# A change to a kernel

A Trainium2 kernel in raw Bass. Each change is traced through the code before it is run; then its result is given, and at the end why.

## The inputs

From the reference program:

~~~python
D_MODEL = 1024
BATCH = 1
SEQ = 256
DEPTH = 1
GRID_W = 64
N_META = 16
EPS = 1e-6
NA_HEADS = 8
NA_HEAD_DIM = 64
NA_WIDTH = NA_HEADS * NA_HEAD_DIM
NA_WIN_H = 8
NA_WIN_W = 16
HG_HEADS = 4
HG_DK = 128
HG_DV = 128
HG_KDIM = HG_HEADS * HG_DK
HG_VDIM = HG_HEADS * HG_DV
HG_CHUNK = 16
D_FF = 4 * D_MODEL
IN_SPLIT = (NA_WIDTH, NA_WIDTH, NA_WIDTH,
            HG_KDIM, HG_KDIM, HG_KDIM, HG_VDIM, HG_VDIM,
            D_MODEL, D_MODEL)
IN_COLS = sum(IN_SPLIT)
DEPTH_2 = 2
CHUNK = 64
POOL_WINDOWS = (2, 4, 8, 16)
POOL_GROUP = D_MODEL // 4
POOL_WIDTH = 4 * POOL_GROUP
SGU_LEN = 128
SGU_HEAD_DIM = 128
SGU_WIDTH = D_MODEL
SGU_HEADS = SGU_WIDTH // SGU_HEAD_DIM
GLA_HEADS = 4
GLA_KW = D_MODEL // 2
GLA_VW = D_MODEL
GLA_DK = GLA_KW // GLA_HEADS
GLA_DV = GLA_VW // GLA_HEADS
GLA_RANK = 16
GLA_TAU = 16.0
SB_HEAD_DIM = 128
SB_WIDTH = D_MODEL
SB_HEADS = SB_WIDTH // SB_HEAD_DIM
SB_QBLOCK = 128
EVEN_IN = sum(EVEN_SIZES)
ODD_IN = sum(ODD_SIZES)
N_ODD = DEPTH_2 // 2
def setup_inputs(seed=0):
    out = dict(first_inputs(seed))
    for name, value in second_inputs(seed + 1).items():
        if name != "x":
            out[name + "_2"] = value
    return out
def setup_inputs(seed=0):
    import zlib
    import numpy as np
    out = dict(_drawn_inputs(seed))
    spreads = {}
    factors = {'hg_norm': 3.026,
     'na_rpb': 6.484,
     'hg_lb_logits': 3.232,
     'pool_scale_2': 4.539,
     'sgu_norm_g_2': 8.0,
     'sgu_b_2': 3.517,
     'gla_gate_b_2': 7.006,
     'gla_norm_g_2': 8.0}
    for name, (base, spread) in spreads.items():
        noise = np.random.default_rng([zlib.crc32(name.encode()), seed]).standard_normal(out[name].shape)
        drawn = base * np.exp(spread * noise) if base else spread * noise
        out[name] = __import__('jax').numpy.asarray(drawn.astype(out[name].dtype))
    for name, factor in factors.items():
        out[name] = (out[name] * factor).astype(out[name].dtype)
    return out
~~~

## The kernel

This version passes the check below. Parts that the changes do not touch are left out, as marked.

~~~python
from contextlib import ExitStack
import numpy as np
import concourse.bass as bass
from concourse import mybir
F32 = mybir.dt.float32
F32R = mybir.dt.float32r
U8 = mybir.dt.uint8
ALU = mybir.AluOpType
ACT = mybir.ActivationFunctionType
AX = mybir.AxisListType
EPS = 1e-6
NRAW = 6
# ... lines 13 to 80 left out
    for n, u in enumerate(out):
        res.append(u)
        if ada and (46 <= n < 51 or 71 <= n < 122 and n % 9 in (0, 2, 3, 4, 6, 8) or 140 <= n < 147 and n % 2 == 0
                    or 158 <= n and n % 3 == 0):
            res.append(ada.pop(0))
    assert not ada
    return res
def bc(ap, dims):
    return bass.AP(ap.tensor, ap.offset, [list(ap.ap[0])] + [list(d) for d in dims])
def flat(x):
    return x.rearrange("p a b -> p (a b)")
SHARED = {"gla_act": ("la", "decay", "glr", "go_ln", "go_rs", "go_sq"),
          "gla_dve": ("gla_at", "gla_inv", "gla_keys", "gla_q", "go_copy", "go_gated", "log_a", "lr_neg", "rest", "scan"),
          "gla_pool": ("at_zero", "far_s", "gla_far", "go_normed"),
# ... lines 95 to 101 stand in the diff
          "sgu_dve": ("vn_mean", "vn_norm", "sgu_z", "zu")}
SHARE = {n: k for k, names in SHARED.items() for n in names}
class Counts:
    def __init__(self, sem):
        self.sem, self.sems, self.n, self.last, self.value, self.by = sem, {}, {}, {}, {}, {}
        self.owner, self.known = None, False
    def start(self, owner):
        self.owner = owner
    def of(self, name):
        name = SHARE.get(name, name)
        if name not in self.sems:
            self.sems[name] = self.sem("s_" + name)
        return self.sems[name]
    def up(self, name, *events):
        key = SHARE.get(name, name)
        assert self.by.setdefault(key, self.owner) == self.owner, name
        self.n[key] = self.last[name] = self.n.get(key, 0) + 1
        for ev in events:
            assert not self.known or self.value[name, ev] == self.n[key], (name, ev)
            self.value[name, ev] = self.n[key]
        return self.of(name), 1
    def at(self, name, event):
        return self.of(name), self.value[name, event] if self.known else self.value.get((name, event), 1)
# ... lines 125 to 137 left out
    def wait_ge(self, sem, value):
        if self.reached.get(sem.name, 0) < value:
            self.reached[sem.name] = value
            self.real.wait_ge(sem, value)
    def dma_start(self, *a, **k):
        return self.real.dma_start(*a, **k)
    def matmul(self, *a, **k):
        return self.real.matmul(*a, **k)
# ... lines 146 to 161 left out
    def scalar_tensor_tensor(self, *a, **k):
        return self.real.scalar_tensor_tensor(*a, **k)
# ... lines 164 to 190 left out
    def tiles(self, label, name, c0, c1, start, unit, leave, k0=0, nk=8, width=256, t0=0):
        nb, kn = width // 128, 8 if width == 128 else 4
        for i, (n, q) in enumerate(in_order((c1 - c0) // width, nk // kn, label in BY_TURNS)):
            if (label, i) in self.behind:
                self.behind.pop((label, i))()
            tiles = [t0 + nb * n + b for b in range(nb)]
            if q == 0:
                start(tiles)
            j = self.unit_of[name, k0 + kn * q, c0 + width * n]
            self.feed(j)
            unit(j, kn * q, kn, tiles)
            self.between()
            self.step()
            if kn * (q + 1) == nk:
                leave(tiles)
                self.left |= {(label, t) for t in tiles}
# ... lines 207 to 241 left out
def nothing(*a):
    pass
def build(nc, ws, par, cst, msk, xt, xk, biasd, negwd, late, bsd, wtd, crd, out):
# ... lines 245 to 248 left out
    with ExitStack() as ctx:
        def sbt(stack, name, shape, dt=F32):
            return stack.enter_context(nc.sbuf_tensor(name, shape, dt))
# ... lines 252 to 254 left out
        up, at, now = c.up, c.at, c.now
# ... lines 256 to 263 left out
        B0s = [sbt(ctx, f"B0{n}", [128, 2112], F32R) for n in "hl"]
# ... lines 265 to 277 left out
        sq = [sq0, sq1, sq2, sq3]
# ... lines 279 to 284 left out
        XU = [sbt(pxu, f"XU{n}", [128, 8, 320], F32R) for n in "hl"]
# ... lines 286 to 331 left out
        B1s = [sbt(ph2, f"B1{n}", [128, 2112], F32R) for n in "hl"]
# ... lines 333 to 371 left out
        go2 = flat(gd).rearrange("p (b k n) -> p b k n", b=2, k=8)
        pgl = ExitStack()
        gq = sbt(pgl, "gq", [128, 4, 256])
        gk = sbt(pgl, "gk", [128, 4, 256])
        gv = sbt(pgl, "gv", [128, 2, 1024])
        KI = sbt(pgl, "KI", [128, 4, 256])
        K2 = sbt(pgl, "K2", [128, 4, 128])
        K3 = sbt(pgl, "K3", [128, 4, 128])
        At = [sbt(pgl, f"At{i}", [128, 384]) for i in range(2)]
        glr = sbt(pgl, "glr", [128, 256])
        A1 = sbt(pgl, "A1", [128, 4, 256])
        A2 = sbt(pgl, "A2", [128, 4, 256])
        A3 = sbt(pgl, "A3", [128, 4, 256])
        dl = sbt(pgl, "dl", [128, 4, 4])
# ... lines 386 to 392 stand in the diff
        sbt(psb, "slpad", [128, 48])
        slp = [[sbt(psb, f"sl{n}{i}", [128, 384], F32R) for n in "hl"] for i in range(2)]
        psb.close()
        pho.close()
        ph2.close()
        banks = [ctx.enter_context(nc.psum_tensor(f"bank{i}", [128, 512], F32)) for i in range(8)]
        bank_of = {}
        def bk(*key):
            return banks[bank_of[key]] if c.known or key in bank_of else banks[0]
        AT_ONCE = ("mlp", "even", "fin", "odd")
        ALONE = ("k", "oo2", "zf", "a", "qk", "glr")
        def tile(label, t, n=256):
            if label in ALONE:
                return bk(label, t)[:, 0:n]
            return bk(label.rstrip("0123") if label[:4] == "down" else label, t // 2)[
                :, 256 * (t % 2):256 * (t % 2) + 256]
# ... lines 409 to 427 left out
        def low_at(j):
            return at("low", j)
# ... lines 430 to 501 left out
        def tensor_program(e):
# ... lines 503 to 507 left out
            w = Walk(unit_of, nothing, between)
# ... lines 509 to 524 left out
            def three(dst, a, b, first, last, low_first):
                for n, (i, j) in enumerate([(1, 0), (0, 0), (0, 1)] if low_first else [(0, 1), (0, 0), (1, 0)]):
                    m = e.matmul(dst, a[i], b[j], start=first and n == 0, stop=last and n == 2)
                return m
            def three_wide(dst, a, b, first, last, step=256):
                width = dst.shape[1]
                for n, (i, j) in enumerate([(0, 1), (0, 0), (1, 0)]):
                    for c in range(0, width, step):
                        m = e.matmul(dst[:, c:c + step], a[i], b[j][:, c:c + step], start=first and n == 0 and c == 0,
                                     stop=last and n == 2 and c + step == width)
                return m
            def two_wide(dst, a, b, first, last):
                width = dst.shape[1]
                for n in range(2):
                    for c in range(0, width, 256):
                        m = e.matmul(dst[:, c:c + 256], a, b[n][:, c:c + 256], start=first and n == 0 and c == 0,
                                     stop=last and n == 1 and c + 256 == width)
                return m
            def t_tiles(label, name, c0, c1, X, ready, freed, k0=0, nk=8, n0=0, n1=256, width=256, xk=0, t0=0,
# ... lines 544 to 550 left out
                def unit(j, q, kn, tiles):
# ... lines 552 to 555 left out
                    hi, lo = (x.rearrange("p (k n) -> p k n", n=width) for x in half(j))
# ... lines 557 to 559 left out
                    for k, b, t in todo:
# ... lines 561 to 566 left out
                        m = three(bk(label, t)[:, 0:n1 - n0], (hi[:, k, s], lo[:, k, s]),
# ... lines 568 to 572 left out
                def leave(tiles):
                    for t in tiles:
                        ring_of(t).give((label, t), *freed(t))
# ... lines 576 to 579 left out
            def t_pairs(label, name, c0, c1, X, ready, freed, ring, k0=0, t0=0, group=None, nk=8, n0=0, xk=0):
# ... lines 581 to 586 left out
                def unit(j, q, kn, tiles):
                    e.wait_ge(*low_at(j))
                    hi, lo = (x.rearrange("p (k n) -> p k n", n=256) for x in half(j))
                    for k in range(4):
                        for event in ready(xk + q + k):
                            e.wait_ge(*at(*event))
                        for b, t in enumerate(tiles):
                            s = slice(128 * b, 128 * b + 128)
                            m = three(of(tile(label, t)), (hi[:, k, s], lo[:, k, s]),
# ... lines 596 to 598 left out
                def leave(tiles):
                    if ends:
                        ring.give((base, tiles[0] // 2), *[event for t in tiles for event in freed(t)])
                w.tiles(label, name, c0, c1, start, unit, leave, k0, nk, t0=t0)
            def t_rows(label, name, c0, c1, X, ready, freed, tokens):
# ... lines 604 to 606 left out
                def unit(j, q, kn, width, col):
                    e.wait_ge(*low_at(j))
                    hi, lo = (x.rearrange("p (k n) -> p k n", n=width) for x in half(j))
                    for b, (t0, t1) in enumerate(tokens):
                        for k in range(kn):
# ... lines 612 to 614 left out
                            if t0 == META2:
                                e.wait_ge(*at("meta2", 0))
                                m = two_wide(bk(label, col, b)[0:t1 - t0, 0:width], XAh[:, q + k, t0:t1],
                                             (lo[:, k, :], hi[:, k, :]), q + k == 0, last)
                            else:
                                m = three_wide(bk(label, col, b)[0:t1 - t0, 0:width],
                                               (X[0][:, q + k, t0:t1], X[1][:, q + k, t0:t1]),
                                               (hi[:, k, :], lo[:, k, :]), q + k == 0, last,
# ... lines 623 to 626 left out
                def leave(col):
                    for b in range(len(tokens)):
                        main.give((label, col, b), *freed(b, col))
                w.rows(label, name, c0, c1, start, unit, leave)
            def square_sum(site, k, *freed):
                if k == 5 or site in AT_ONCE:
                    side.take("sums", site)
                e.wait_ge(*(at("sq_add", (site, k)) if k == 5 or site in AT_ONCE else at("sq", (site, k))))
# ... lines 635 to 656 left out
            def mean_squares():
                units.append(0)
                if len(units) == 3:
# ... lines 660 to 664 left out
                    e.matmul(ps[:, 0:272], cst_("ones"), sq[0][:, :], start=True, stop=True).then_inc(
# ... lines 666 to 832 left out
            def pool_product(n):
                j = unit_of["pool_w", 4 * n, 0]
                e.wait_ge(*low_at(j))
                hi, lo = (x.rearrange("p (k n) -> p k n", n=256) for x in half(j))
                for t in range(4 * n, 4 * n + 4):
# ... lines 838 to 840 left out
                    for k in range(2):
                        e.wait_ge(*at("p_high", 2 * g + k))
                        e.wait_ge(*at("p_low", 2 * g + k))
                        kk = 2 * (g % 2) + k
                        m = three(tile("pw", t), (hi[:, kk, s], lo[:, kk, s]),
# ... lines 846 to 955 left out
                    for n in range(2):
                        m = e.matmul(bk("glr", 0)[:, 0:258], w2[:, k, :], F0[1 - n][:, k, 0:258],
                                     start=k == 0 and n == 0, stop=k == 7 and n == 1)
                m.then_inc(*up("mm", ("glr", 0), ("unit", j)))
            def low_rank_done(tiles):
                side.give(("glr", 0), ("glr_norm", 0))
            w.behind["qk", 2] = lambda: w.tiles("glr", "odd_in", 2048, 2176, lambda tiles: side.take("glr", 0), low_rank,
                                                low_rank_done, width=128)
            first("qk", "odd_in", F0, "odd")
            sums.clear()
            t_rows("gv", "odd_in", 1024, 2048, X, X_of("odd"), lambda b, col: [("gv", (col, b))], HALVES)
            w.steps = 2
            t_tiles("gcd", "odd_in", 5136, 7184, X, X_of("odd"), lambda t: [("silu", ("gcd", t))])
            w.drain()
# ... lines 970 to 982 stand in the diff
                e.wait_ge(*at("sb_high", hh))
                e.wait_ge(*at("sb_low", hh))
                e.wait_ge(*at("neg", 0))
                hi, lo = slp[hh % 2]
                for n, part in enumerate((lo, hi)):
                    e.matmul(ps[:, 0:384], neg[:, 128:256], part[:, :], start=n == 0, stop=False)
                    m = e.matmul(ps[:, 128:256], neg[:, 0:128], part[:, 256:384], start=False,
                                 stop=n == 1)
                m.then_inc(*up("after", hh))
                side.give(("after", hh), ("sb_sum", hh))
                yield
                ps = side.take("sov", hh)
                e.wait_ge(*at("sb_w", hh))
                e.wait_ge(*at("sb_v", (p, 1)))
                e.matmul(ps[:, 0:256], vv[:, 0, 128 * j:128 * j + 128], zs[hh % 3][:, 0:256], start=True, stop=False)
                e.matmul(ps[:, 128:256], vv[:, 1, 128 * j:128 * j + 128], zs[hh % 3][:, 256:384], start=False,
                         stop=True).then_inc(*up("sov", hh))
                side.give(("sov", hh), ("yb1", hh))
# ... lines 1001 to 1009 stand in the diff
            t_tiles("oo0", "odd_out", 0, 1024, (B0h, B0l), lambda k: [("ya1_high", k), ("ya1_low", k)],
                    lambda t: [("h_oo", (0, t))])
            w.drain()
            def last_sum(k):
                for b in range(2):
                    n = slice(128 * b, 128 * b + 128)
                    if k == 5:
                        side.take("sums", ("out", b))
                        e.wait_ge(*at("sq_add", ("out", 5)))
                    else:
                        e.wait_ge(*at("sq", ("out", 6) if k == 6 else ("out", 7, b)))
                    e.matmul(bk("sums", ("out", b))[:, n], cst_("ones"), sq_of("out", 0 if k == 5 else k)[:, n],
                             start=k == 5, stop=k == 7).then_inc(*up("sums", ("out", k, b)))
            def first_six():
# ... lines 1024 to 1032 left out
        def scalar_program(e):
# ... lines 1034 to 1050 left out
            w = Walk(unit_of, feed_for, nothing)
# ... lines 1052 to 1066 left out
            def tiles(label, name, c0, c1, leave, **k):
                w.tiles(label, name, c0, c1, nothing, nothing, leave, **k)
            def tanh_of(label, t, ps, event):
                n = thr.take()
                e.wait_ge(*at("mm", (label, t)))
                e.activation(th[n][:, 0:ps.shape[1]], ps, ACT.Tanh, scale=0.5).then_inc(*up("tanh", event))
# ... lines 1073 to 1075 left out
                def leave(ts):
                    for t in ts:
                        n = tanh_of(label, t, tile(label, t), (label, t))
                        thr.give(n, ("silu", (label, t)))
                return leave
            def to(label, dst, name, event, scale=None, n=256):
                def leave(ts):
                    for t in ts:
                        e.wait_ge(*at("mm", (label, t)))
                        if scale is None:
                            e.copy(dst(t), tile(label, t, n)).then_inc(*up(name, event(t)))
                        else:
                            e.mul(dst(t), tile(label, t, n), scale(t)).then_inc(*up(name, event(t)))
                return leave
            def square(site, k, event, scale=1.0):
                n = squares.take()
                e.wait_ge(*at(*event))
                e.activation(sq[n][:, 0:256], h[:, k, 16:272], ACT.Square, scale=scale).then_inc(*up("sq", (site, k)))
# ... lines 1094 to 1102 left out
            def rsqrt(site, ps, N, after, rs=rsB):
                e.wait_ge(*at(*after))
                e.activation(lnb[:, 0:N], ps, ACT.Ln, bias=EPS, scale=1.0 / 1024).then_inc(*up("ln", site))
                e.wait_ge(*now("ln"))
                e.activation(rs[:, 0:N], lnb[:, 0:N], ACT.Exp, scale=-0.5).then_inc(*up("rs", site))
            def unnormed_high(site, dst, k, event, scale):
                e.wait_ge(*at(*event))
                e.activation(dst[:, k, 0:256], h[:, k, 16:272], ACT.Identity, scale=scale).then_inc(
                    *up("xu_high", (site, k)))
            def shift_high(dst, layer):
                e.copy(dst[:, :, 256:258], bc(adaT[:, layer, 0:8], [[1, 8], [0, 2]])).then_inc(
# ... lines 1114 to 1119 left out
            def shifted(label, t, dst, name):
                e.wait_ge(*at(label + "_scaled", t))
                e.activation(dst, dst, ACT.Identity, bias=shc[:, t:t + 1]).then_inc(*up(name, t))
            table(LN_SET)
            e.wait_ge(one["par"], 16)
            for k in range(8):
                e.wait_ge(x_sem[k // 2], 16)
                e.activation(XUh[:, k, 0:272], hK[:, k, :], ACT.Identity, scale=par_("norm_mix", k)).then_inc(
# ... lines 1128 to 1133 left out
            for k in range(8):
                e.activation((vt[k // 2 % 3] if k % 2 else sq[k // 2])[:, :], hK[:, k, :], ACT.Square).then_inc(
                    *up("sq", ("mix", k)))
# ... lines 1137 to 1155 left out
            tiles("k", "w_in", 512, 1024, nothing)
            tiles("q", "w_in", 0, 512, nothing)
# ... lines 1158 to 1195 left out
                def leave(col):
                    for b in range(3):
                        d, n = (M[0:32, :], 32) if b == 0 else (N[:, b - 1, :], 128)
                        e.wait_ge(*at("mm", (label, col, b)))
                        if b == 0:
                            e.wait_ge(*at("meta_zero", "rows"))
                        e.copy(d, bk(label, col, b)[0:n, :]).then_inc(*up(label, (col, b)))
                return leave
            def rows(label, name, c0, c1, leave):
                w.rows(label, name, c0, c1, nothing, nothing, leave)
# ... lines 1206 to 1212 left out
                def leave(ts):
                    for t in ts:
                        thr.give(tanh_of(label, t, tile(label, t, N), (label, t)), ("gates", (label, t)))
# ... lines 1216 to 1224 left out
            e.activation(flat(gna[:, 0:4, :]), crow[:, :], ACT.Tanh, scale=0.5).then_inc(*up("par", "c"))
            def recurrence():
# ... lines 1227 to 1261 left out
                for hh in range(4):
                    n = squares.take()
                    e.wait_ge(*at("ro_copy", hh))
                    e.activation(sq[n][:, 0:256], oS[hh], ACT.Square).then_inc(*up("ro_sq", hh))
# ... lines 1266 to 1270 left out
                for r in range(2):
                    v = flat((SF if r == 0 else EP)[0][:, :, :])
                    e.wait_ge(*at("ro_sum", 2 * r + 1))
                    e.activation(v, bk("rsum", r)[:, :], ACT.Ln, bias=EPS, scale=1.0 / 128).then_inc(*up("ro_ln", r))
                    e.wait_ge(*now("ro_ln"))
                    e.activation(v, v, ACT.Exp, scale=-0.5).then_inc(*up("ro_rs", r))
# ... lines 1277 to 1285 left out
            def g20(ts):
                for t in ts:
# ... lines 1288 to 1290 left out
                    dst = gna[:, t - 4, :] if t < 12 else ghg[:, t - 12, :]
                    e.wait_ge(*at("mm", ("g20", t)))
                    e.activation(dst, tile("g20", t), ACT.Tanh, scale=0.5).then_inc(*up("tanh", ("gate", t)))
            tiles("g20", "w_in", 3584, 5632, g20)
            w.steps = 2
            tiles("na", "w_na_out", 0, 1024, nothing, nk=4)
# ... lines 1297 to 1313 left out
                def leave(ts):
                    for t in ts:
                        n = thr.take()
                        e.wait_ge(*at("mm", (label, t)))
                        e.activation(th[n][:, 0:256], tile(label, t), ACT.Relu).then_inc(*up("relu", (g, t)))
                        th_at[label, t] = n
                        thr.give(n, ("u2", (g, t)))
                    for t in ts:
                        m = u_slots.take()
                        e.wait_ge(*at("relu", (g, t)))
                        e.activation(u2[m][:, :], th[th_at[label, t]][:, 0:256], ACT.Square).then_inc(
                            *up("u2", (g, t)))
                        e.wait_ge(*now("u2"))
                        e.wait_ge(*at("mm", u_end[g]))
                        e.copy(u_parts(g)[0][:, t, 0:256], u2[m][:, :]).then_inc(*up("u_high", (g, t)))
                        u_at[g, t] = m
                        u_slots.give(m, ("u_low", (g, t)))
                return leave
            def up0_out(ts):
                up_to("up0", 0)(ts)
                if ts[0] == 4:
                    e.wait_ge(*at("sums", ("mlp", 7)))
                    e.activation(lnb[:, 0:256], bk("sums", "mlp")[:, 0:256], ACT.Ln, bias=EPS,
                                 scale=1.0 / 1024).then_inc(*up("ln", "mlp"))
                    e.wait_ge(*now("ln"))
                    e.wait_ge(*at("xn", ("mix", 7)))
                    e.activation(rs2[:, :], lnb[:, 0:256], ACT.Exp, scale=-1.0).then_inc(*up("rs", "mlp"))
# ... lines 1341 to 1343 left out
                    e.activation(nfs[:, :], nfs[:, :], ACT.Exp, scale=0.5).then_inc(*up("par", "final"))
# ... lines 1345 to 1356 left out
            for g in range(4):
# ... lines 1358 to 1361 left out
                tiles(f"down{g}", "w_down", 0, 1024, down_out if g == 3 else nothing, k0=8 * g)
            def scaled_even():
                for step in range(1, 11):
                    if step == 2:
                        e.wait_ge(*at("sums", ("even", 7)))
                        e.activation(lnb[:, 0:256], bk("sums", "even")[:, 0:256], ACT.Ln, bias=EPS * EPS,
                                     scale=1.0 / 1024).then_inc(*up("ln", "even"))
                        e.wait_ge(*now("ln"))
                        e.activation(r12[:, :], lnb[:, 0:256], ACT.Exp, scale=-0.5).then_inc(*up("rs", "even"))
# ... lines 1371 to 1378 left out
            tiles("a", "even_in", 0, 1024, nothing)
# ... lines 1380 to 1388 left out
            def straight(label, dst):
                def leave(col):
                    for b in range(2):
                        e.wait_ge(*at("mm", (label, col, b)))
                        e.copy(dst(col, b), bk(label, col, b)[:, :]).then_inc(*up(label, (col, b)))
# ... lines 1394 to 1407 left out
            def ga_out(ts):
                if ts[0] == 0:
                    e.wait_ge(*at("vn_mean", 1))
                    e.activation(ss[:, :, 4:5], ss[:, :, 4:5], ACT.Ln, bias=EPS, scale=1.0 / 1024).then_inc(
                        *up("vn_rs", "ln"))
                    e.wait_ge(*now("vn_rs"))
                    e.activation(ss[:, :, 5:6], ss[:, :, 4:5], ACT.Exp, scale=-0.5).then_inc(*up("vn_rs", "rs"))
# ... lines 1415 to 1423 left out
            tiles("u", "even_in", 1024, 1536, nothing)
            pool_product(0)
            tiles("u", "even_in", 1536, 2048, nothing, t0=4)
# ... lines 1427 to 1456 left out
            def odd_first():
                a2 = [flat(wide(A2, g)) for g in range(2)]
                for step in range(1, 12):
# ... lines 1460 to 1470 left out
                    for g in range(2):
# ... lines 1472 to 1478 left out
                        if step == 9 + g:
                            e.wait_ge(*at("la", ("abs", g)))
                            e.activation(a2[g], a2[g], ACT.Exp, scale=-1.0).then_inc(*up("la", ("exp", g)))
# ... lines 1482 to 1484 left out
            def gla():
                a1, a2, a3, ki = ([flat(wide(x, g)) for g in range(2)] for x in (A1, A2, A3, KI))
                def growing(g):
                    e.wait_ge(*at("scan", g))
                    e.activation(a1[g], a3[g], ACT.Exp, scale=1.0 / 16).then_inc(*up("decay", ("up", g)))
                    e.activation(flat(wide(dl, g)),
                                 wide(A3, g).rearrange("p h (c t) -> p (h c) t", t=64)[:, :, 63:64].rearrange(
                                     "p c o -> p (c o)"), ACT.Exp, scale=1.0 / 16).then_inc(*up("decay", ("ends", g)))
                def rest_of(g):
                    e.activation(ki[g], a3[g], ACT.Exp, scale=-1.0 / 16).then_inc(*up("decay", ("down", g)))
                    e.wait_ge(*at("rest", g))
                    e.activation(a2[g], a2[g], ACT.Exp, scale=1.0 / 16).then_inc(*up("decay", ("rest", g)))
# ... lines 1497 to 1505 left out
                for hh in range(4):
# ... lines 1507 to 1509 left out
                    for v in range(2):
                        e.wait_ge(*at("go_copy", hh))
                        e.activation(sq[ns[v]][:, 0:256], oG[hh][:, 256 * v:256 * v + 256], ACT.Square).then_inc(
# ... lines 1513 to 1520 left out
                for r in range(2):
                    v = flat(wide(A1, r))
                    e.wait_ge(*at("go_sum", 2 * r + 1))
                    e.activation(v, bk("gsum", r)[:, :], ACT.Ln, bias=EPS, scale=1.0 / 256).then_inc(*up("go_ln", r))
                    e.wait_ge(*now("go_ln"))
                    e.activation(v, v, ACT.Exp, scale=-0.5).then_inc(*up("go_rs", r))
# ... lines 1527 to 1538 left out
            w.behind["qk", 2] = lambda: tiles("glr", "odd_in", 2048, 2176, nothing, width=128)
            tiles("qk", "odd_in", 0, 1024, nothing)
# ... lines 1541 to 1549 left out
            def breaking(hh):
                z, l = zs[hh % 3], sl[hh % 3]
                e.wait_ge(*at("sz", hh))
                if hh >= 3:
                    e.wait_ge(*at("sov", hh - 3))
                e.copy(z[:, :], bk("sz", hh)[:, 0:384]).then_inc(*up("sb_z", hh))
                e.wait_ge(*now("sb_z"))
                if hh >= 3:
                    e.wait_ge(*at("sb_low", hh - 3))
                e.activation(l[:, :], z[:, :], ACT.Abs).then_inc(*up("sb_s", (hh, 0)))
                e.wait_ge(*now("sb_s"))
                e.activation(l[:, :], l[:, :], ACT.Exp, scale=-1.0).then_inc(*up("sb_s", (hh, 1)))
                e.wait_ge(*now("sb_s"))
                e.activation(l[:, :], l[:, :], ACT.Ln, bias=1.0).then_inc(*up("sb_s", (hh, 2)))
                e.wait_ge(*at("sb_l", hh))
                if hh >= 2:
                    e.wait_ge(*at("after", hh - 2))
                e.copy(slp[hh % 2][0][:, :], l[:, :]).then_inc(*up("sb_high", hh))
                yield
                e.wait_ge(*at("sb_masked", hh))
                e.activation(z[:, :], z[:, :], ACT.Exp).then_inc(*up("sb_w", hh))
                yield
                late_high(hh)
                yield
            def late_high(hh):
                e.wait_ge(*at("yb1", hh))
# ... lines 1576 to 1593 stand in the diff
                tiles(f"sq{p}", "odd_in", 2064 + 256 * p, 2320 + 256 * p, sb_to(f"sq{p}", qq, "sb_q", 128 ** -0.5))
                tiles(f"sk{p}", "odd_in", 3088 + 256 * p, 3344 + 256 * p, sb_to(f"sk{p}", kk, "sb_k", 1.0))
                rows(f"sv{p}", "odd_in", 4112 + 256 * p, 4368 + 256 * p, sb_rows)
                w.side.append(in_turn(breaking(2 * p), breaking(2 * p + 1)))
            tiles("oo0", "odd_out", 0, 1024, nothing)
            w.drain()
            def oo_out(ts):
                for t in ts:
                    if t == 7:
                        n = squares.take()
                        sq_at["out", 7] = n
                        for b in range(2):
                            e.wait_ge(*at("h_oo", (1, 7, b)))
                            e.activation(sq[n][:, 128 * b:128 * b + 128], h[:, 7, 16 + 128 * b:144 + 128 * b],
                                         ACT.Square).then_inc(*up("sq", ("out", 7, b)))
                    else:
                        square("out", t, ("h_oo", (1, t)))
                        e.activation(gc[:, t, :], h[:, t, 16:272], ACT.Identity, scale=par_("final_g", t)).then_inc(
# ... lines 1612 to 1615 left out
            for b in range(2):
                n = slice(128 * b, 128 * b + 128)
                e.wait_ge(*at("sums", ("out", 7, b)))
                e.activation(lnb[:, n], bk("sums", ("out", b))[:, n], ACT.Ln, bias=EPS, scale=1.0 / 1024).then_inc(
                    *up("ln", ("out", b)))
                e.wait_ge(*now("ln"))
                e.activation(rsB[:, n], lnb[:, n], ACT.Exp, scale=-0.5).then_inc(*up("rs", ("out", b)))
        def vector_program(e):
            c.start("dve")
            feed = Feed(items)
            def feed_for(j):
                for i, u, it in feed.until(j + 1 + AHEAD):
                    if it[0] == "m":
                        e.wait_ge(*at("high", u))
                        hi, lo = half(u)
                        c = slice(512 if u == 0 else 0, 1024)
                        e.tensor_tensor(lo[:, c], slot(i)[:, c], hi[:, c].bitcast(F32), ALU.subtract).then_inc(
                            *up("low", u))
                        if it[5] == 128:
                            hi, lo = (z.rearrange("p (k n) -> p k n", n=16)[:, 1::2, :] for z in (hi, lo))
                            e.wait_ge(*now("low"))
                            e.tensor_copy(hi, lo).then_inc(*up("beside", 0))
# ... lines 1638 to 1653 left out
            w = Walk(unit_of, feed_for, nothing)
# ... lines 1655 to 1664 left out
            def low(dst, v, high, name, event):
                e.wait_ge(*at(*high))
                e.tensor_tensor(dst[1], v, dst[0].bitcast(F32), ALU.subtract).then_inc(*up(name, event))
            def unnormed_low(site, dst, k, gain):
                e.wait_ge(*at("xu_high", (site, k)))
                e.scalar_tensor_tensor(dst[1][:, k, 0:256], h[:, k, 16:272], gain, dst[0][:, k, 0:256].bitcast(F32),
                                       ALU.mult, ALU.subtract).then_inc(*up("xu_low", (site, k)))
            def shift_low(dst, layer):
                e.wait_ge(*at("shift_high", layer))
                e.tensor_tensor(dst[1][:, :, 256:258], bc(adaT[:, layer, 0:8], [[1, 8], [0, 2]]),
                                dst[0][:, :, 256:258].bitcast(F32), ALU.subtract).then_inc(*up("shift_low", layer))
            def shifted_tokens(site, layer, gain, rs, step):
                def low_of(k):
                    e.wait_ge(*at("xa_high", (site, k)))
                    e.scalar_tensor_tensor(XAl[:, k, 16:272], va[k % 3], adaT[:, layer, k:k + 1],
                                           XAh[:, k, 16:272].bitcast(F32), ALU.add, ALU.subtract).then_inc(
# ... lines 1681 to 1695 left out
            def times_norm(label, t, dst, rs):
                e.wait_ge(*at("mm", (label, t)))
                e.tensor_copy(shc[:, t:t + 1], bk(label, t)[:, 256:257])
                e.tensor_tensor(dst, bk(label, t)[:, 0:256], rs, ALU.mult).then_inc(*up(label + "_scaled", t))
# ... lines 1700 to 1702 left out
            for k in range(8):
                e.wait_ge(x_sem[k // 2], 16)
                e.wait_ge(*at("xu_high", ("mix", k)))
                e.scalar_tensor_tensor(XUl[:, k, 0:272], hK[:, k, :], par_("norm_mix", k), XUh[:, k, 0:272].bitcast(F32),
                                       ALU.mult, ALU.subtract).then_inc(*up("xu_low", ("mix", k)))
                if k == 0:
                    e.wait_ge(*at("first_high", 0))
                    hi, lo = half(0)
                    e.tensor_tensor(lo[:, 0:512], slot(0)[:, 0:512], hi[:, 0:512].bitcast(F32), ALU.subtract).then_inc(
# ... lines 1712 to 1714 left out
            for k in range(0, 8, 2):
                v = take_vt("mean", k)
                e.wait_ge(*at("sq", ("mix", k + 1)))
                e.tensor_tensor(sq[k // 2][:, :], sq[k // 2][:, :], v[:, :], ALU.add).then_inc(*up("sq_pair", k))
# ... lines 1719 to 1721 left out
                if k:
# ... lines 1723 to 1725 left out
                    e.tensor_tensor(sq[0][:, :], sq[0][:, :], sq[k // 2][:, :], ALU.add).then_inc(*up("sq_sum", k))
            def scaled():
                def low_of(k):
                    low((XAh[:, k, 0:272], XAl[:, k, 0:272]), vt_of("mix", k)[:, :], ("xa_high", ("mix", k)), "xa_low",
# ... lines 1730 to 1749 left out
            def tiles(label, name, c0, c1, leave, **k):
                w.tiles(label, name, c0, c1, nothing, nothing, leave, **k)
            def rows(label, name, c0, c1):
                w.rows(label, name, c0, c1, nothing, nothing, nothing)
            def silu(label, dst):
                def leave(ts):
                    for t in ts:
                        silu_of(label, t, dst(t), (label, t))
                return leave
            def silu_of(label, t, dst, event):
                e.wait_ge(*at("tanh", (event[0], event[1] | 1)))
                e.scalar_tensor_tensor(dst, th_of(event)[:, 0:256], 1.0, tile(label, t), ALU.add,
# ... lines 1762 to 1783 left out
            for i in (1, 2):
                e.tensor_tensor(LB[i], lb4[:, :, i - 1, :], LB[0], ALU.subtract).then_inc(*up("lb", ("diff", i)))
# ... lines 1786 to 1798 left out
            def attention():
# ... lines 1800 to 1818 left out
                for s in range(10):
# ... lines 1820 to 1834 left out
                    if s >= 2:
                        yield
                        if s % 2:
                            p = s // 2 - 1
                            e.wait_ge(*at("na_high", p))
                            e.tensor_tensor(by_eights(B0l[:, p, :]), eights(bk("pv", p)[:, 0:256]),
                                            by_eights(B0h[:, p, :].bitcast(F32)), ALU.subtract).then_inc(
# ... lines 1842 to 1845 left out
            def gates(label, d, f_, k_):
                def leave(ts):
                    o = 16 if d == 0 else 0
                    for t in ts:
                        tt = th_of((label, t))
                        e.wait_ge(*at("tanh", (label, t)))
                        e.wait_ge(*at("lb", "nkc"))
                        todo = [(f_[:, t, :], tt[:, o:o + 256], "fb", "fa"), (k_[:, t, :], tt[:, o:o + 256], "nkc", "kc")]
                        if d == 0:
                            todo += [(fm[:, 0, t, :], tt[:, 0:16], "fb", "fa"), (fm[:, 1, t, :], tt[:, 0:16], "nkc", "kc")]
                        for dst, x, by, plus in todo:
                            x = e.tensor_scalar(dst, x, lbc(by, d, t), lbc(plus, d, t), ALU.mult, ALU.add)
                        x.then_inc(*up("gates", (label, t)))
# ... lines 1859 to 1924 left out
            def hg_low(hh):
                low((B0h[:, 4 + hh, 0:256], B0l[:, 4 + hh, 0:256]), oS[hh], ("hg_high", hh), "hg_low", hh)
# ... lines 1927 to 1944 left out
            def hg_mix(ts):
# ... lines 1946 to 1954 left out
                for t in ts:
                    low((XAh[:, t, 16:272], XAl[:, t, 16:272]), gna[:, t, :], ("x2_high", t), "x2_low", t)
            tiles("hg", "w_hg_out", 0, 1024, hg_mix, nk=4)
            def add_to_h(label, name, event, scale):
                def leave(ts):
                    for t in ts:
                        ps = tile(label, t)
                        e.wait_ge(*at("mm", (label, t)))
                        e.scalar_tensor_tensor(h[:, t, 16:272], ps, scale(t), h[:, t, 16:272], ALU.mult,
                                               ALU.add).then_inc(*up(name, event(t)))
# ... lines 1965 to 1970 left out
            def up_low(g):
                def leave(ts):
                    for t in ts:
                        hi, lo = u_parts(g)
                        low((hi[:, t, 0:256], lo[:, t, 0:256]), u2_of(g, t)[:, :], ("u_high", (g, t)), "u_low", (g, t))
# ... lines 1976 to 1994 left out
            for g in range(4):
# ... lines 1996 to 2003 left out
                tiles(f"down{g}", "w_down", 0, 1024, down_out if g == 3 else nothing, k0=8 * g)
# ... lines 2005 to 2013 left out
            tiles("a", "even_in", 0, 1024, nothing)
            def pool_side():
                for g in range(4):
# ... lines 2017 to 2039 left out
                    e.scalar_tensor_tensor(p[:, :, :], cur[:, :, 16:272], 1.0 / (2 << g), src[:, :, 16:272], ALU.mult,
                                           ALU.subtract).then_inc(*up("pf_s", (g, 0)))
# ... lines 2042 to 2046 left out
                    e.tensor_tensor(p[:, :, 0:16], p[:, :, 0:16], src[:, :, 16:32], ALU.subtract).then_inc(
                        *up("pf", g))
                    yield
                    for n in range(2):
                        low((B1h[:, 2 * g + n, 0:256], B1l[:, 2 * g + n, 0:256]), p[:, n, :], ("p_high", 2 * g + n),
# ... lines 2052 to 2059 left out
            def late(name, j, n):
                hi, lo = (B0, B1)[n]
                low((hi[:, j, 0:256], lo[:, j, 0:256]), vt_of(name, j)[:, 0:256], (name + "_high", j),
# ... lines 2063 to 2166 left out
            def log_decay(g):
# ... lines 2168 to 2170 left out
                e.tensor_tensor(x, flat(wide(A1, g)), x, ALU.subtract).then_inc(*up("log_a", g))
# ... lines 2172 to 2175 left out
            def gla():
                a1, a2, q, k, ki = ([flat(wide(x, g)) for g in range(2)] for x in (A1, A2, gq, gk, KI))
                def queries(g):
# ... lines 2179 to 2181 left out
                    e.tensor_tensor(wide(A2, g).rearrange("p h (c t) -> p (h c) t", t=64), ends,
                                    wide(A3, g).rearrange("p h (c t) -> p (h c) t", t=64), ALU.subtract).then_inc(
# ... lines 2184 to 2204 left out
                def masked(hh):
# ... lines 2206 to 2210 left out
                    for po in (0, 64):
                        dst = A[po:po + 64, :].rearrange("p (a c) -> p a c", c=64)[:, po // 64::4, :]
                        e.tensor_tensor(dst, ps[po:po + 64, 0:128].rearrange("p (a c) -> p a c", c=64),
# ... lines 2214 to 2240 left out
            def gla_low(j):
                low((B0h[:, j, 0:256], B0l[:, j, 0:256]), oG[j // 2][:, 256 * (j % 2):256 * (j % 2) + 256],
                    ("ya1_high", j), "ya1_low", j)
            w.side += [odd_first(), gla()]
            w.behind["qk", 2] = lambda: tiles("glr", "odd_in", 2048, 2176, nothing, width=128)
            tiles("qk", "odd_in", 0, 1024, nothing)
# ... lines 2247 to 2254 left out
            def breaking(hh):
                z, l = zs[hh % 3], sl[hh % 3]
                e.wait_ge(*at("sb_s", (hh, 2)))
                e.scalar_tensor_tensor(l[:, :], z[:, :], 0.0, l[:, :], ALU.max, ALU.add).then_inc(*up("sb_plus", hh))
                e.wait_ge(*now("sb_plus"))
                dg = l[:, :].rearrange("p (a c) -> p a c", c=128)[:, 0::2, :]
                e.tensor_tensor(dg, dg, bc(cst_("strict"), [[0, 2], [1, 128]]), ALU.mult).then_inc(*up("sb_l", hh))
                hi, lo = slp[hh % 2]
                e.wait_ge(*at("sb_high", hh))
                e.tensor_tensor(lo[:, :], l[:, :], hi[:, :].bitcast(F32), ALU.subtract).then_inc(*up("sb_low", hh))
                yield
                e.wait_ge(*at("after", hh))
                e.tensor_tensor(z[:, :], bk("after", hh)[:, 0:384], z[:, :], ALU.add).then_inc(*up("sb_sum", hh))
                dz = z[:, :].rearrange("p (a c) -> p a c", c=128)[:, 0::2, :]
                e.wait_ge(*now("sb_sum"))
                e.tensor_tensor(dz, dz, bc(cst_("negsb"), [[0, 2], [1, 128]]), ALU.add).then_inc(*up("sb_masked", hh))
                yield
                v = take_vt("yb1", hh)
                e.wait_ge(*at("sov", hh))
                e.wait_ge(*at("silu", ("gcd", 8 + hh)))
                e.scalar_tensor_tensor(v[:, 0:256], bk("sov", hh)[:, 0:256], 0.5, gd[:, hh, :], ALU.mult,
                                       ALU.mult).then_inc(*up("yb1", hh))
                free_vt(("yb1", hh), ("yb1_low", hh))
                owed.append(hh)
                if len(owed) > 1:
# ... lines 2280 to 2287 stand in the diff
            tiles("oo0", "odd_out", 0, 1024, add_to_h("oo0", "h_oo", lambda t: (0, t), gate1))
            w.drain()
            while owed:
                late("yb1", owed.pop(0), 1)
            for t in range(8):
                e.wait_ge(*at("h_oo", (0, t)))
            tiles("oo1", "odd_out", 0, 768, add_to_h("oo1", "h_oo", lambda t: (1, t), gate1), k0=8)
            def last_pair(ts):
                add_to_h("oo2", "h_oo", lambda t: (1, t), gate1)(ts[:-1])
                e.wait_ge(*at("mm", ("oo2", 7)))
                for b in range(2):
                    x = h[:, 7, 16 + 128 * b:144 + 128 * b]
                    e.scalar_tensor_tensor(x, tile("oo2", 7)[:, 128 * b:128 * b + 128], gate1(7), x, ALU.mult,
                                           ALU.add).then_inc(*up("h_oo", (1, 7, b)))
# ... lines 2302 to 2313 left out
        def gpsimd_program(e):
            c.start("pool")
            w = Walk(unit_of, nothing, nothing)
            def tiles(label, name, c0, c1, leave=nothing, **k):
                w.tiles(label, name, c0, c1, nothing, nothing, leave, **k)
            def rows(label, name, c0, c1):
                w.rows(label, name, c0, c1, nothing, nothing, nothing)
            def squares(*sites):
                def leave(ts):
                    for site in sites:
                        for t in ts:
                            if 1 <= t < (8 if site in AT_ONCE else 6):
                                a, b = sq_of(site, 0), sq_of(site, t)
                                e.wait_ge(*at("sq", (site, t)))
                                if t > 1:
                                    e.wait_ge(*at("sq_add", (site, t - 1)))
                                e.tensor_tensor(a[:, 0:256], a[:, 0:256], b[:, 0:256], ALU.add).then_inc(
                                    *up("sq_add", (site, t)))
# ... lines 2332 to 2431 left out
            for g in range(4):
# ... lines 2433 to 2436 left out
                tiles(f"down{g}", "w_down", 0, 1024, squares("even") if g == 3 else nothing, k0=8 * g)
# ... lines 2438 to 2448 left out
            w.rows("vn", "even_in", 2048, 3072, nothing, nothing, lambda col: squares("fin")((6, 7) if col else range(6)))
# ... lines 2450 to 2507 left out
            for p in range(4):
                tiles(f"sq{p}", "odd_in", 2064 + 256 * p, 2320 + 256 * p)
                tiles(f"sk{p}", "odd_in", 3088 + 256 * p, 3344 + 256 * p)
# ... lines 2511 to 2515 left out
        def sq_of(*key):
            return sq[sq_at.get(key, 0)]
# ... lines 2518 to 2621 left out
~~~

## The check

Each version is built for the chip and then run in the instruction-level simulator with its race detector on. The run must end, and the outputs must be finite and agree with the reference within bounds. A version can fail by a data race, a semaphore race, a deadlock, NaN or inf, wrong values, a read of memory that it has not written, or a refusal by the build. The simulator fills memory that was never written with NaN and refuses most reads of bytes that still belong to an earlier tile.

## Change 1, to the kernel above

~~~diff
--- before.py
+++ after.py
@@ -95,7 +95,7 @@
           "recurrence_act": ("ro_ln", "ro_rs", "ro_sq", "at_meta", "at_off"),
           "recurrence_pool": ("fq", "hm", "hm_s"),
           "breaking_act": ("sb_s", "sb_v", "sb_w", "sb_z"),
-          "breaking_dve": ("sb_l", "sb_masked", "sb_plus", "sb_sum"),
+          "breaking_dve": ("sb_qlow", "sb_klow", "sb_l", "sb_masked", "sb_plus", "sb_sum"),
           "setup_dve": ("lb", "vs", "masks", "gain"),
           "attention_dve": ("most", "score", "share"),
           "sgu_act": ("vn_rs", "vn_sum"),
@@ -386,7 +386,11 @@
         oG = [flat(z[:, 2 * i:2 * i + 2, :]) for z in (A2, A3) for i in range(2)]
         pgl.close()
         psb = ExitStack()
-        kqv = [[sbt(psb, f"{n}{i}", [128, 2, 256]) for n in ("sq_", "sk_", "sv_")] for i in range(3)]
+        sqp_ = [[sbt(psb, f"sq{n}{i}", [128, 2, 256], F32R) for n in "hl"] for i in range(2)]
+        svp = [sbt(psb, f"sv_{i}", [128, 2, 256]) for i in range(2)]
+        sbt(psb, "skpad", [128, 16])
+        skp = [[sbt(psb, f"sk{n}{i}", [128, 2, 256], F32R) for n in "hl"] for i in range(2)]
+        sbt(psb, "zspad", [128, 48])
         zs = [sbt(psb, f"zs{i}", [128, 384]) for i in range(3)]
         sl = [sbt(psb, f"sl{i}", [128, 384]) for i in range(3)]
         neg = sbt(psb, "neg", [128, 256], F32R)
@@ -970,13 +974,14 @@
             w.steps = 1
             def breaking(hh):
                 j, p = hh % 2, hh // 2
-                qq, kk, vv = kqv[p % 3]
+                qq, kk, vv = sqp_[p % 2], skp[p % 2], svp[p % 2]
                 ps = side.take("sz", hh)
-                e.wait_ge(*at("sb_q", hh))
-                e.wait_ge(*at("sb_k", hh))
-                e.matmul(ps[:, 0:256], kk[:, j, 0:128], qq[:, j, :], start=True, stop=True)
-                e.matmul(ps[:, 256:384], kk[:, j, 128:256], qq[:, j, 128:256], start=True,
-                         stop=True).then_inc(*up("sz", hh))
+                e.wait_ge(*at("sb_qlow", hh))
+                e.wait_ge(*at("sb_klow", hh))
+                for c, n in ((0, 0), (256, 128)):
+                    m = three(ps[:, c:c + 256 - n], [x[:, j, n:n + 128] for x in kk], [x[:, j, n:256] for x in qq],
+                              True, True, True)
+                m.then_inc(*up("sz", hh))
                 side.give(("sz", hh), ("sb_z", hh))
                 yield
                 ps = side.take("after", hh)
@@ -1001,9 +1006,9 @@
                 yield
             for p in range(4):
                 t_tiles(f"sq{p}", "odd_in", 2064 + 256 * p, 2320 + 256 * p, X, X_of("odd"),
-                        lambda t: [("sb_q", 2 * p + t)])
+                        lambda t: [("sb_qlow", 2 * p + t)])
                 t_tiles(f"sk{p}", "odd_in", 3088 + 256 * p, 3344 + 256 * p, X, X_of("odd"),
-                        lambda t: [("sb_k", 2 * p + t)])
+                        lambda t: [("sb_klow", 2 * p + t)])
                 t_rows(f"sv{p}", "odd_in", 4112 + 256 * p, 4368 + 256 * p, X, X_of("odd"),
                        lambda b, col: [("sb_v", (p, b))], HALVES)
                 w.side.append(in_turn(breaking(2 * p), breaking(2 * p + 1)))
@@ -1576,18 +1581,20 @@
                 e.wait_ge(*at("mm", b_end["yb1"]))
                 e.copy(B1h[:, hh, 0:256], vt_of("yb1", hh)[:, 0:256]).then_inc(*up("yb1_high", hh))
             for p in range(4):
-                qq, kk, vv = kqv[p % 3]
+                qq, kk, vv = sqp_[p % 2][0], skp[p % 2][0], svp[p % 2]
                 def sb_to(label, dst, name, scale):
                     def leave(ts):
                         for t in ts:
                             e.wait_ge(*at("mm", (label, t)))
-                            if p >= 3:
-                                e.wait_ge(*at("sov", 2 * p - 5))
+                            if p >= 2:
+                                e.wait_ge(*at("sz", 2 * p - 3))
                             e.mul(dst[:, t, :], tile(label, t), scale).then_inc(*up(name, 2 * p + t))
                     return leave
                 def sb_rows(col):
                     for b in range(2):
                         e.wait_ge(*at("mm", (f"sv{p}", 0, b)))
+                        if p >= 2:
+                            e.wait_ge(*at("sov", 2 * p - 3))
                         e.copy(vv[:, b, :], bk(f"sv{p}", 0, b)[:, 0:256]).then_inc(*up("sb_v", (p, b)))
                 if p == 0:
                     e.wait_ge(*at("go", 3))
@@ -2280,8 +2287,17 @@
                     late("yb1", owed.pop(0), 1)
                 yield
             for p in range(4):
-                tiles(f"sq{p}", "odd_in", 2064 + 256 * p, 2320 + 256 * p, nothing)
-                tiles(f"sk{p}", "odd_in", 3088 + 256 * p, 3344 + 256 * p, nothing)
+                def sb_low(label, dst, name, scale):
+                    def leave(ts):
+                        for t in ts:
+                            hi, lo = (x[:, t, :] for x in dst)
+                            e.wait_ge(*at("sb_" + name, 2 * p + 1))
+                            e.scalar_tensor_tensor(lo, tile(label, t), scale, hi.bitcast(F32), ALU.mult,
+                                                   ALU.subtract).then_inc(*up(f"sb_{name}low", 2 * p + t))
+                    return leave
+                tiles(f"sq{p}", "odd_in", 2064 + 256 * p, 2320 + 256 * p,
+                      sb_low(f"sq{p}", sqp_[p % 2], "q", 128 ** -0.5))
+                tiles(f"sk{p}", "odd_in", 3088 + 256 * p, 3344 + 256 * p, sb_low(f"sk{p}", skp[p % 2], "k", 1.0))
                 rows(f"sv{p}", "odd_in", 4112 + 256 * p, 4368 + 256 * p)
                 w.side.append(in_turn(breaking(2 * p), breaking(2 * p + 1)))
             e.wait_ge(*at("ada_out", (1, 2)))
~~~

### Trace

1. Hunks in order.
 - SHARED: `sb_qlow` and `sb_klow` join `breaking_dve`, one semaphore incremented by the vector engine.
 - Buffers: nine `kqv` tiles become `sqp_` (2 slots, hi/lo, F32R), `svp` (2 slots), `skpad`, `skp` (2 slots, hi/lo, F32R) and `zspad`. `zs`, `sl`, `neg` and `slp` move up.
 - Tensor `breaking`: waits on the low events, and two `three` groups into the `sz` bank, columns 0:256 and 256:384.
 - Tensor `t_tiles`: the sq and sk banks are freed by `sb_qlow` and `sb_klow`.
 - Scalar: q/k writes wait for `sz` 2p-3 when p >= 2; v writes wait for `sov` 2p-3.
 - Vector: `sb_low` writes the low halves from PSUM and hi.

2. Index arithmetic of the new product. For `(c, n) = (0, 0)` the destination is `ps[:, 0:256]`, the weights are columns 0:128 of kk and the moving operand is columns 0:256 of qq. For `(256, 128)` they are `ps[:, 256:384]`, 128:256 and 128:256. These are the old shapes. With `low_first` True, the terms are lo·hi, hi·hi, hi·lo, with start on the first and stop on the last. Names `c`, `n` and `m` are local to the generator, and it does not use the outer `c` itself. The second group's start clears bits over the whole bank, but the Trainium skill (PSUM) says only bits are cleared, not data, and group one has already finished. The values are kept.

3. Are the operands legal? `e.mul` writes an F32R tile from PSUM, in the style of `e.copy(B1h...)`. The low write is `scalar_tensor_tensor(lo, tile, scale, hi.bitcast(F32), MULT, SUBTRACT)`: one PSUM tensor and one SBUF tensor on the vector engine, into 4-byte SBUF. Both matmul operands are F32R, and a 128-column F32R product already stands in the `neg` matmul. It subtracts hi from the same scaled product that hi rounds, so hi + lo is the scaled value to F32R's two-part precision; `three` drops only lo·lo. No value problem.

4. Who writes the bytes before the first read? For p = 0: scalar writes hi for t = 0, 1, with `sb_q` 0 and 1. Vector waits `at("sb_q", 1)` and writes lo 0 and 1, with `sb_qlow` 0 and 1. The same holds for k. Tensor `breaking(0)` waits for `sb_qlow` 0 and `sb_klow` 0. Each is after the scalar's hi write through the vector's wait. The direct `sb_q` wait that was removed is therefore covered.

5. Do scalar and vector meet in one PSUM bank? Tiles t = 0 and 1 share a bank by `tile(label, t)`. Vector waits for event 2p+1, the scalar's last read of that bank, before its read of t = 0. That full-pair wait closes the collision. `t_pairs` gives the bank back with the freed events of both tiles, now vector events, so the next tensor write follows both readers. The line that sends these labels to `t_pairs` is left out; the printed give of either helper names the events per tile.

6. Slot reuse. p = 0, 1: first use. p = 2: slot 0, scalar waits for `sz` 1, the last product of pair 0, and vector's lo follows through `sb_q` 5. p = 3: slot 1, wait for `sz` 3. The sk tiles pass through the same `sb_to`. For v, p = 2 waits for `sov` 1 and p = 3 for `sov` 3; each is the last reader of its slot. No reader of q, k or v is missed.

7. Can these earlier waits deadlock? `sov` 1 needs `sb_w` 1, which scalar itself issues in a side chunk. Pair 0's generators are appended after the v rows of p = 0. Each tile call has nk/kn = 8/4 = 2 units, hence two calls of `step`. Every engine's `breaking` has three yields, six chunks per pair. By the scalar's v leave at p = 2, p = 1 has given four steps from q and k plus those from v, and p = 2 has given four more: at least eight, above six. The bodies of `step` and `in_turn` are left out. For q at p = 2, `sz` 1 lies behind at most four chunks in sequence, and p = 1 alone provides four steps. On the scalar engine, chunk two waits for `sz` 1 already. No cycle is visible.

8. Does vector's new leave hold up what tensor needs? It waits for `sb_q`, which waits for `mm` of a unit whose weights vector fed before (`feed(j)` precedes the leave and runs AHEAD). Tensor's chunks at the same step need vector chunks issued in `step`, before the leave. Tensor's `sz` of pair p comes only after pair p's v rows. This closes too.

9. Semaphore sharing. The key `breaking_dve` has one owner, `dve`, and the values follow its issue order; the Trainium skill says the vector queue is strict FIFO. `sb_q` and `sb_k` stay unshared under scalar. No new incrementer arrives.

10. Overlay, in bytes from the base of `pgl`: gq 0, gk 4096, gv 8192, KI 16384, K2 20480, K3 22528, At 24576, glr 27648, A1 28672, A2 32768, A3 36864, dl 40960, end 41024. New `psb`: sq 0–8192, sv to 12288, pad to 12352, sk to 20544, pad to 20736, zs to 25344, sl to 29952, neg 29952–30976, pad to 31168, slp to 37312. That is below 41024, so the peak does not grow. The growth is 2304 bytes.

11. Which moved tiles meet new old owners? q, k and v are written behind scalar's `go` 3 wait at p = 0, and zs and sl later still. slp formerly ended at 35008, already inside A2 (`oG[0]`, `oG[1]`); it now reaches 37312, inside `oG[2]`. Its scalar write waits for `sb_l`, and its vector write waits for `sb_high`, which follows that scalar write; so the vector reads of oG lie ahead if `gla` has been drained, and the drain line is left out on that engine.

12. `neg` was at 27648–28672, exactly glr; it is now in A1, which holds the `go_rs` factors. Its writer and wait are in left-out lines. If that writer's engine had waited only for glr's last reader, a data race would follow; if it has waited for the end of the gla phase, none does. The printed lines do not decide it.

13. Weighing. The arithmetic, PSUM sharing, slot reuse and step order all close. The riskiest new access is vector's read of the sq/sk bank and write of lo; `e.wait_ge(*at("sb_" + name, 2 * p + 1))` closes it, with `sz` 2p-3 behind it. The residual risk is a data race from the moved `neg` over A1. The forecast is a pass.

Verdict before the run: it passes the check (chance of passing: 73 in 100).

### Result

The version passed the check. It also gave the right result on a Trainium2 chip.

## Why change 1 passed

A near version failed with a data race:

~~~text
PsumBankConflict: PSUM bank conflict (core 0): DVE READ(bank2) and the earlier Activation READ(bank2) both use PSUM bank 2, partitions 0-31, and nothing orders them: the earlier instruction is Activation instruction #741 and engine DVE is only synchronized with Activation instructions through #740.
Prior Instruction I-9928 : ACT Activation out=[dt.float32r@sqh0_set+256:[[512, 128], [1, 256]]] in=[dt.float32@bank2_set+256:[[512, 128], [1, 256]], 0, 0.08838834764831845, 0] func=ActivationFunctionType.Identity  update:S[s_sb_q]++1
[cut]
~~~

From that version to this one:

~~~diff
--- before.py
+++ after.py
@@ -2292,5 +2292,5 @@
                         for t in ts:
                             hi, lo = (x[:, t, :] for x in dst)
-                            e.wait_ge(*at("sb_" + name, 2 * p + t))
+                            e.wait_ge(*at("sb_" + name, 2 * p + 1))
                             e.scalar_tensor_tensor(lo, tile(label, t), scale, hi.bitcast(F32), ALU.mult,
                                                    ALU.subtract).then_inc(*up(f"sb_{name}low", 2 * p + t))
~~~

The easiest place to break is the PSUM bank that holds one pair of sq or sk tiles. `tile(label, t)` takes `bk(label, t // 2)`, so t = 0 fills columns 0:256 and t = 1 fills columns 256:512 of one bank. Scalar reads both through `e.mul`, and vector now reads both again for the low halves. The line that keeps them apart is `e.wait_ge(*at("sb_" + name, 2 * p + 1))`: it waits for scalar's last read of the bank even before vector reads t = 0.

The near version waited for `2 * p + t`. Its message names Activation #741, which reads `bank2_set+256` (tile t = 1) into `sqh0_set+256` and increments `s_sb_q`, while DVE was synchronized only through #740. The DVE instruction is not printed; it is likely the low write of t = 0, released after `sb_q` 0. The columns differ, but the bank and the partitions are shared.

The rule is the message's, and the Trainium skill's PSUM page states it too: two engines on one bank and quadrant collide, two reads included. The freed events `sb_qlow` and `sb_klow` hold the bank until vector has read it, after scalar. For slot reuse, `sz` 2p-3 and `sov` 2p-3 cover the last readers. The version also gave the right result on a chip; the near version on a chip is not run.

The trace in hindsight. The forecast was right. Step 5 decided it: tiles 0 and 1 share a bank, and vector waits for event 2p+1 before its read of t = 0. The byte sums recount: the new `psb` ends at 37312 against 35008 before, 2304 more, below 41024. Step 7 on step order rested on the left-out bodies of `step` and `in_turn`, step 11 on a left-out drain, and step 12 left the writer of `neg` open. The pass shows no deadlock and no reported race at the moved `neg` or at `slp` over `oG[2]`; it does not show which unseen wait orders them.

To carry over. When a second engine starts to read PSUM tiles that share a bank, check that it waits for the first engine's last read of the whole bank, not of its own tile, and that the bank is given back only after the later reader.
